# A change to a kernel

A Trainium2 kernel in Tile. Each change is traced through the code before it is run; then its result is given, and at the end why.

## The inputs

From the reference program:

~~~python
D_MODEL = 1024
BATCH = 1
SEQ = 256
DEPTH = 2
N_MIXERS = 4
HEADS_PER_GROUP = 4
GROUP_WIDTH = D_MODEL // N_MIXERS
HD = GROUP_WIDTH // HEADS_PER_GROUP
MIX_WIDTH = N_MIXERS * GROUP_WIDTH
NSA_HEADS = HEADS_PER_GROUP
NSA_CMP_LEN = 32
NSA_CMP_STRIDE = 16
NSA_CMP_HIDDEN = 4 * HD
NSA_SEL_LEN = 64
NSA_TOPK = 16
NSA_WINDOW = 512
DIFF_HEADS = HEADS_PER_GROUP
DIFF_QK_DIM = HD // 2
DIFF_V_DIM = HD
GLA_HEADS = HEADS_PER_GROUP
GLA_DK = HD // 2
GLA_DV = HD
GLA_GATE_RANK = 16
GLA_TAU = 16.0
HG_HEADS = HEADS_PER_GROUP
HG_DK = HD
HG_DV = HD
CHUNK = 64
Q_BLOCK = 128
D_FF = 7 * D_MODEL // 2
N_EXPERTS = 8
TOP_K = 2
D_FF_EXPERT = 7 * D_MODEL // 2
PLE_DIM = 256
EPS = 1e-6
NEG = -1e30
BIG = 1e30
IN_COLS = sum(IN_SPLITS)
kernel_name = 'hybrid_nsa_diff_gla_hgrn2_moe_block'
~~~

The reference program's inputs, by name, type and shape:

~~~text
x: float32 [1, 256, 1024]
p: float32 [2, 1, 256, 256]
norm_attn: float32 [2, 1024]
w_in: float32 [2, 1024, 3228]
w_out: float32 [2, 1024, 1024]
nsa_cmp_pos: float32 [2, 2, 32, 64]
nsa_cmp_w1: float32 [2, 2, 2048, 256]
nsa_cmp_w2: float32 [2, 2, 256, 64]
nsa_qk_gain: float32 [2, 4, 64]
diff_qk_gain: float32 [2, 2, 32]
diff_lambda: float32 [2, 4, 32]
diff_norm: float32 [2, 64]
gla_w_gate2: float32 [2, 16, 128]
gla_b_gate: float32 [2, 128]
gla_norm: float32 [2, 64]
hgrn_lb_logits: float32 [2, 256]
hgrn_norm: float32 [2, 64]
norm_ffn: float32 [2, 1024]
ffn_w_gate: float32 [1, 1024, 3584]
ffn_w_up: float32 [1, 1024, 3584]
ffn_w_down: float32 [1, 3584, 1024]
moe_router: float32 [1, 1024, 8]
moe_w_gate: float32 [1, 8, 1024, 3584]
moe_w_up: float32 [1, 8, 1024, 3584]
moe_w_down: float32 [1, 8, 3584, 1024]
ple_norm: float32 [2, 1024]
ple_w_gate: float32 [2, 1024, 1024]
ple_w_proj: float32 [2, 256, 1024]
~~~

## The kernel

This version passes the check below. Parts that the changes do not touch are left out, as marked.

~~~python
import math
from bisect import bisect
from contextlib import ExitStack, contextmanager
import numpy as np
import concourse.bass as bass
import concourse.tile as tile
from concourse import mybir
from concourse._compat import with_exitstack
F32 = mybir.dt.float32
F32R = mybir.dt.float32r
BF16 = mybir.dt.bfloat16
U8 = mybir.dt.uint8
I32 = mybir.dt.int32
U32 = mybir.dt.uint32
AF = mybir.ActivationFunctionType
ALU = mybir.AluOpType
AX = mybir.AxisListType
P = 128
D = 1024
NK = D // P
DEPTH = 2
EPS = 1e-6
NEG = -1e30
N_EXP = 8
NB = 7
RAW = 2048
PAR = {}
_o = 0
for _n, _w in (("lam", 128), ("dn", 64), ("gn", 64), ("rn", 64), ("lb", 512), ("cg", 6), ("pos", 32),
               ("w2", 256), ("wg2", 128), ("router", 64)):
    PAR[_n] = slice(_o, _o + _w)
    _o += _w
NPAR = _o
CF = {}
_o = 0
for _n, _w in (("ident", 128), ("esel", 3 * 10), ("rsel", 3 * 128), ("sel", 64), ("dup", 256), ("hm2", 2),
               ("hm4", 4), ("hm2m", 2), ("hm4m", 4), ("hm4s", 4), ("valid", 2), ("iota", 128), ("iota8", 8)):
    CF[_n] = slice(_o, _o + _w)
    _o += _w
NCF = _o
CB = {}
_o = 0
for _n, _w in (("ident", 128), ("causal", 128), ("cmp", 64), ("tri", 128), ("ones", 128), ("bd", 256)):
    CB[_n] = slice(_o, _o + _w)
    _o += _w
NCB = _o
TURNS = (((0, 0), (0, 1), (0, 2), (0, 3), (1, 3), (1, 0), (1, 1), (1, 2)),
         ((0, 0), (0, 1), (0, 2), (1, 0), (1, 1), (1, 2), (0, 3), (1, 3)))
W = (50.0, 58.0, 34.0, 18.0)
LEVELS = (256, 128, 64, 32, 16, 8, 4, 2)
@with_exitstack
def decoder_trunk(ctx: ExitStack, tc: tile.TileContext, A, out, stop=None, tap=None):
    nc = tc.nc
    sb = ctx.enter_context(tc.tile_pool(name="sb", bufs=1))
    ps = ctx.enter_context(tc.tile_pool(name="ps", bufs=1, space=bass.MemoryType.PSUM))
    dr = ctx.enter_context(tc.tile_pool(name="dr", bufs=1, space=bass.MemoryType.DRAM))
    BUFS = {"raw": 3, "hi": 2, "lo": 2, "x": 2, "g": 1, "par": 1, "sm": 20, "sm2": 4, "d": 2, "c": 4, "e": 2}
    MIXER = {"A2": (4, 2048), "S1": (4, 1024), "A1": (2, 1024), "k2": (3, 2048), "ll": (2, 3168), "q": (5, 4096),
             "x": (2, 8192), "S8": (4, 8192), "k1": (3, 1024), "at": (6, 1024), "F1": (1, 1024), "tc": (1, 4608),
             "Vt": (1, 7168), "mix": (1, 8192)}
    FFN = ({"S1": (14, 1024), "hi+": (2, 8192), "lo+": (2, 8192), "raw+": (6, 8192), "S8": (2, 8192),
            "S2": (4, 2048)},
           {"hi+": (1, 8192), "lo+": (1, 8192), "S8": (2, 8192), "raw+": (9, 8192), "S1": (4, 1024),
            "S2": (6, 2048)})
    count = [0]
    turn = {}
    phase = {}
    @contextmanager
    def phase_pool(name, bufs):
        with tc.tile_pool(name=name, bufs=1, reuse_waits="tile") as pool:
            for tag, (n, size) in bufs.items():
                count[0] += 1
                pool.tile([P, size // 4], F32, name=f"{tag}_{count[0]}", tag=tag, bufs=n)
            phase.update(pool=pool, bufs={tag: n for tag, (n, _) in bufs.items()})
            turn.update(hi=0, lo=0)
            yield
            phase.clear()
    def T(tag, shape, dt=F32, keep=False):
        count[0] += 1
        name = f"{tag}_{count[0]}"
        if phase and tag + "+" in phase["bufs"] and not keep:
            n = BUFS[tag] + phase["bufs"][tag + "+"]
            turn[tag] = (turn.get(tag, -1) + 1) % n
            if turn[tag] >= BUFS[tag]:
                return phase["pool"].tile(shape, dt, name=name, tag=tag + "+", bufs=n - BUFS[tag])
        if tag in BUFS and not (phase and tag in phase["bufs"]):
            return sb.tile(shape, dt, name=name, tag=tag, bufs=BUFS[tag])
        return phase["pool"].tile(shape, dt, name=name, tag=tag, bufs=phase["bufs"][tag])
    def PS(tag, shape, dt=F32):
        count[0] += 1
        return ps.tile(shape, dt, name=f"p{tag}_{count[0]}", tag="p" + tag, bufs=BUFS[tag])
    V, S, G, PE = nc.vector, nc.scalar, nc.gpsimd, nc.tensor
    def f(ap):
        return ap.bitcast(F32)
    def act_copy(o, i, scale=1.0):
        return S.activation(o, i, AF.Copy, scale=scale)
    plan = []
    def plan_layer(i):
        c = A["win_c"][i]
        t = A["win_t"][i]
        plan.extend((t[0], t[1], c[0], c[1], c[2]))
        plan.extend(A["cmp_w1"][i, t] for t in range(4))
        plan.extend((c[3], c[4], c[5]))
        plan.extend(t[n] for n in range(2, 8))
        plan.extend(A["w_out"][i, t] for t in range(4))
        ends.append(len(plan))
        plan.extend((A["p"][i], A["ple_proj"][i]))
        if i == 0:
            for f2 in range(12):
                plan.extend((A["ffn_gu"][2 * f2], A["ffn_gu"][2 * f2 + 1], A["ffn_dn"][f2]))
            plan.extend(A["ffn_gu"][f] for f in range(24, 28))
            plan.extend((A["ffn_dn"][12], A["ffn_dn"][13]))
        else:
            gu = [(e, b) for e in range(N_EXP) for b in range(NB)]
            for n, (e, b) in enumerate(gu):
                plan.extend(A["moe_gu"][e, b, t] for t in range(4))
                if n:
                    e1, b1 = gu[n - 1]
                    plan.extend(A["moe_dn"][e1, 2 * b1 + t] for t in range(2))
            plan.extend(A["moe_dn"][N_EXP - 1, 2 * (NB - 1) + t] for t in range(2))
        plan.extend(A["ple_gate"][i, t] for t in range(4))
        ends.append(len(plan))
    ends = []
    for i in range(DEPTH):
        plan_layer(i)
    ring = []
    at = [0, 0]
    def load_next():
        if at[0] < len(plan):
            src = plan[at[0]]
            n = src.shape[1]
            t = T("raw", [P, RAW], keep=bisect(ends, at[0]) != bisect(ends, at[1]))
            nc.sync.dma_start(t[:, :n], src)
            ring.append(t[:, :n])
            at[0] += 1
    def pop():
        while at[0] < min(at[1] + BUFS["raw"] + phase["bufs"].get("raw+", 0) - 1, len(plan)) or at[0] <= at[1]:
            load_next()
        at[1] += 1
        return ring.pop(0)
    last = {}
    def split(x, o_hi, o_lo, note=True):
        a = act_copy(o_hi, x)
        b = V.tensor_tensor(o_lo, x, f(o_hi), op=ALU.subtract)
        if note:
            last.update(act=a, dve=b)
        return a, b
    ready = []
    fence = {}
    def ahead(n, parts=2):
        ready.extend([pop_split(parts) for _ in range(n)])
    def hold():
        fence.update(last)
    def follow(ins, before):
        tc.add_manual_dep(ins.ins, before.ins.name,
                          mybir.DependencyInfo(mybir.DependencyClass.NoSync, mybir.DependencyReason.DATA),
                          reason="order")
    def after(ins, eng):
        if eng in fence:
            follow(ins, fence[eng])
    @contextmanager
    def in_order():
        line.append(None)
        yield
        line.clear()
    line = []
    def pe(ins):
        if line:
            if line[0]:
                follow(ins, line[0])
            line[0] = ins
    def pop_split(parts=2):
        if ready:
            return ready.pop(0)
        r = pop()
        n = r.shape[1]
        hi, lo = T("hi", [P, RAW], F32R)[:, :n], T("lo", [P, RAW], F32R)[:, :n]
        for c in range(0, n, n // parts):
            cs = slice(c, c + n // parts)
            a, b = split(r[:, cs], hi[:, cs], lo[:, cs], False)
            after(a, "act")
            after(b, "dve")
        return hi, lo
    def mm3(o, lh, ll, rh, rl, start, stop):
        pe(PE.matmul(o, lh, rh, start=start, stop=False))
        pe(PE.matmul(o, lh, rl, start=False, stop=False))
        pe(PE.matmul(o, ll, rh, start=False, stop=stop))
    def mm(o, l, r, start=True, stop=True):
        pe(PE.matmul(o, l, r, start=start, stop=stop, skip_group_check=True))
    h = sb.tile([P, 2, D], F32, name="h")
    cf = sb.tile([P, NCF], F32, name="cf")
    nc.sync.dma_start(h[:, 0, :], A["x"][0])
    nc.sync.dma_start(cf[:, :P], A["const_f"][:, :P])
    one = sb.tile([P, 1], F32, name="one")
    V.memset(one, 1.0)
    ident = cf[:, CF["ident"]]
    def transpose(o, i):
        pe(PE.transpose(o, i, ident[:i.shape[0], :i.shape[0]]))
    mhalf = sb.tile([P, 8], F32, name="mhalf")
    V.memset(mhalf, -0.5)
    def rstd(ss, n, w):
        r = T("sm", [P, w])
        V.tensor_scalar(r[:n], ss[:n], EPS, None, op0=ALU.add)
        G.tensor_tensor(r[:n], r[:n], mhalf[:n, :w], op=ALU.pow)
        return r
    def gain_row(name, i):
        g = T("g", [P, D])
        src = A[name]
        nc.scalar.dma_start(g, bass.AP(tensor=src.tensor, offset=src.offset + i * D, ap=[[0, P], [1, D]]))
        return g
    def norm(g, cn, x, t):
        ss = T("sm", [P, 2])
        for q in range(2):
            cols = slice(q * 512, (q + 1) * 512)
            S.activation(cn[:, t, cols], h[:, t, cols], AF.Square, scale=1.0 / 32.0, accum_out=ss[:, q:q + 1])
        rs = T("sm", [P, 1])
        V.scalar_tensor_tensor(rs, ss[:, 0:1], EPS, ss[:, 1:2], op0=ALU.add, op1=ALU.add)
        G.tensor_tensor(rs, rs, mhalf[:, :1], op=ALU.pow)
        for q in range(2):
            cols = slice(q * 512, (q + 1) * 512)
            V.scalar_tensor_tensor(cn[:, t, cols], h[:, t, cols], rs, g[:, cols], op0=ALU.mult, op1=ALU.mult)
            transposed(cn, t, q, *x)
    def two():
        return T("x", [P, NK, 256], F32R), T("x", [P, NK, 256], F32R)
    def transposed(x, t, q, xh, xl):
        pt = PS("e", [P, 4, P])
        for c in range(4):
            transpose(pt[:, c, :], x[:, t, (4 * q + c) * P:(4 * q + c + 1) * P])
        split(pt, xh[:, 4 * q:4 * q + 4, t * P:(t + 1) * P], xl[:, 4 * q:4 * q + 4, t * P:(t + 1) * P])
    g_next = gain_row("norm_attn", 0)
    nc.sync.dma_start(h[:, 1, :], A["x"][1])
    cb = sb.tile([P, NCB], BF16, name="cb")
    msk = sb.tile([P, 7, 64], U8, name="msk")
    identb = cb[:, CB["ident"]]
    def consts(first):
        if first:
            nc.scalar.dma_start(cf[:, P:], A["const_f"][:, P:])
            nc.scalar.dma_start(cb, A["const_b"])
        n = 9 * P + (7 * 64 if first else 0)
        tf = T("S8", [P, 9 * P + 7 * 64])[:, :n]
        nc.scalar.dma_start(tf, A["const_t"][:, :n])
        tcat = T("tc", [P, 9 * P], F32R)
        G.tensor_copy(tcat, tf[:, :9 * P])
        if first:
            G.tensor_copy(msk.rearrange("p a b -> p (a b)"), tf[:, 9 * P:])
        return tcat
    begun = {}
    def product_part(acc, q, xh, xl, w=None, ts=(0, 1)):
        wh, wl = [v.rearrange("p (k n) -> p k n", k=2) for v in w or pop_split()]
        for t in ts:
            for n in range(2):
                for kk in range(2):
                    k = 2 * q + kk
                    begun[id(acc[t][n])] = begun.get(id(acc[t][n]), 0) + 1
                    mm3(acc[t][n], xh[:, k, t * P:(t + 1) * P], xl[:, k, t * P:(t + 1) * P],
                        wh[:, kk, n * 512:(n + 1) * 512], wl[:, kk, n * 512:(n + 1) * 512],
                        begun[id(acc[t][n])] == 1, begun[id(acc[t][n])] == NK)
                yield 1.3
    def now(stream):
        while True:
            try:
                next(stream)
            except StopIteration as e:
                return e.value
    def weave(*streams):
        left = {n: [g, 0.0, total] for n, (g, total) in enumerate(streams)}
        values = [None] * len(streams)
        while left:
            for n in sorted(left, key=lambda n: left[n][1] / left[n][2]):
                try:
                    w = next(left[n][0])
                except StopIteration as e:
                    values[n] = e.value
                    del left[n]
                    break
                if w:
                    left[n][1] += w
                    break
            else:
                raise RuntimeError("the streams wait for each other")
        return values
    def mixers(i, g_attn):
        lam_init = 0.8 - 0.6 * math.exp(-0.3 * i)
        par = T("par", [P, NPAR])
        if i == 0:
            load_next()
            load_next()
        nc.scalar.dma_start(par, A["params"][i])
        tcat = consts(i == 0)
        cg = par[:, PAR["cg"]]
        cn = T("S8", [P, 2, D])
        xh, xl = two()
        ahead(2)
        for t in range(2):
            norm(g_attn, cn, (xh, xl), t)
        if i:
            follow(S.preload_act_table_set(ACT_SET), last["act"])
        Vt = T("Vt", [P, 2, 896])
        mix = T("mix", [P, 2, D])
        v_slc, v_win, d_v, g_v, r_i = 0, 64, 128, 384, 640
        dup = cf[:, CF["dup"]]
        def t_group():
            acc = [PS("d", [P, 424]) for _ in range(2)]
            for q in range(2):
                yield from t_part(acc, q, (0, 1))
            return acc
        def t_part(acc, q, ts, w=None):
            wh, wl = [v.rearrange("p (k n) -> p k n", k=4) for v in w or pop_split()]
            for kk in range(4):
                for t in ts:
                    k = 4 * q + kk
                    mm3(acc[t], xh[:, k, t * P:(t + 1) * P], xl[:, k, t * P:(t + 1) * P],
                        wh[:, kk, :], wl[:, kk, :], k == 0, k == NK - 1)
                yield 0.55 * len(ts)
        def c_pair():
            wh, wl = pop_split()
            wh = wh.rearrange("p (k n) -> p k n", k=NK)
            wl = wl.rearrange("p (k n) -> p k n", k=NK)
            o = PS("d", [P, 2, 256])
            for c in range(2):
                for k in range(NK):
                    mm3(o[:, c, :], wh[:, k, c * P:(c + 1) * P], wl[:, k, c * P:(c + 1) * P],
                        xh[:, k, :], xl[:, k, :], k == 0, k == NK - 1)
                    if k % 4 == 3:
                        yield 1.3
            return o
        gz = T("S8", [P, 2, 2, 396])
        z, ls = gz[:, 0], gz[:, 1]
        gl = T("sm2", [P, 2, 16])
        acc = [PS("d", [P, 424]) for _ in range(2)]
        w = [pop_split() for _ in range(2)]
        for t in range(2):
            for q in range(2):
                now(t_part(acc, q, (t,), w[q]))
            V.tensor_copy(gl[:, t, :], acc[t][:, 268:284])
            act_copy(z[:, t, :268], acc[t][:, :268])
# ... lines 337 to 343 left out
        pst = PS("c", [P, 2, 10])
        o = now(c_pair())
        sq = T("S1", [P, 256])
        S.activation(sq, o[:, 0, :], AF.Square)
        sqs = [sq]
        kn = T("S1", [P, 256])
        V.tensor_scalar(kn, o[:, 0, :], cg[:, 1:2], None, op0=ALU.mult)
        kv = T("S1", [P, 256])
        act_copy(kv, o[:, 1, :])
        o = now(c_pair())
        sq = T("A2", [P, 2, 256])
        S.activation(sq, o, AF.Square)
# ... lines 356 to 363 left out
        G.tensor_tensor(rk, rk, mhalf[:, 0:1].unsqueeze(1).to_broadcast([P, 2, 10]), op=ALU.pow)
        pt = PS("c", [10, 256])
        for t in range(2):
            transpose(pt[:, t * P:(t + 1) * P], rk[:, t, :])
        rst = T("S1", [10, 256])
        V.tensor_copy(rst, pt)
        pr = PS("c", [P, 256])
        mm(pr, rsel[:, :P], rst)
# ... lines 372 to 385 left out
        def spread(dst, src, m, n):
            V.tensor_tensor(dst, src.unsqueeze(1).to_broadcast([P, n, 256]),
                            m.unsqueeze(2).to_broadcast([P, n, 256]), op=ALU.mult)
# ... lines 389 to 405 left out
        pd = PS("e", [P, 2, 256])
# ... lines 407 to 432 left out
        S.activation(sg, pht, AF.Exp, scale=-1.0)
# ... lines 434 to 456 left out
        S.activation(kcT, pkc, AF.Copy, scale=cg[:, 2:3])
        glr = T("S1", [17, 256])
        G.memset(glr, 1.0)
        pt = PS("c", [P, 256])
# ... lines 461 to 468 left out
        S.activation(ls, ls, AF.Exp, scale=-1.0)
        S.activation(ls, ls, AF.Ln, bias=one)
# ... lines 471 to 493 left out
        def finish(m, t, po):
            osl = mix[:, t, m * 256:(m + 1) * 256].rearrange("p (h d) -> p h d", d=64)
            s2 = T("F1", [P, 4, 64])
            S.activation(s2, po, AF.Square, scale=0.125)
            ss = T("sm", [P, 4])
            V.tensor_reduce(ss, s2, axis=AX.X, op=ALU.add)
            rs = rstd(ss, P, 4)
            if m == 1:
                V.tensor_tensor(osl, po, ngain.unsqueeze(1).to_broadcast([P, 4, 64]), op=ALU.mult)
            else:
                V.tensor_tensor(osl, po, osl, op=ALU.mult)
            V.tensor_tensor(osl, osl, rs.unsqueeze(2).to_broadcast([P, 4, 64]), op=ALU.mult)
        ngain = T("sm2", [P, 64])
        S.mul(ngain, par[:, PAR["dn"]], 1.0 - lam_init)
        def scores(qs, heads, t, ka):
            o = PS("c", [P, len(heads), (t + 1) * P])
            for a, hd in enumerate(heads):
                mm(o[:, a, :], qs[:, hd, t * P:(t + 1) * P], ka[:, :(t + 1) * P], True, False)
                mm(o[:, a, t * P:], identb, cb[:, CB["causal"]], False, True)
            return o
# ... lines 514 to 526 left out
        def turned(t, p, on_act):
            n = p.shape[1]
            pt = PS("c", [P, n, t + 1, P])
            for a in range(n):
                for kb in range(t + 1):
                    transpose(pt[:, a, kb, :], p[:, a, kb * P:(kb + 1) * P])
            s = T("A2", [P, n, t + 1, P])
            if on_act:
                act_copy(s, pt)
            else:
                V.tensor_copy(s, pt)
            return s
        def weighted(po, s, vof):
            for a in range(s.shape[1]):
                for kb in range(s.shape[2]):
                    mm(po[:, a, :], s[:, a, kb, :], vof(a, kb), kb == 0, kb == s.shape[2] - 1)
# ... lines 543 to 581 left out
        def differential(t, c, hs):
# ... lines 583 to 585 left out
            W = T("A1", [P, n, (t + 1) * P])
# ... lines 587 to 610 left out
        def halves(ap, B):
            return ap.rearrange("p (b s r) -> p b s r", s=2, r=B // 2)
        def decays(c):
            src = slice(268, 396) if c == 0 else slice((c - 1) * P, c * P)
            E = T("S8", [P, 8, 256])
# ... lines 616 to 635 left out
        def head_pair(E, q, d):
            Z = T("S8", [P, 2, 8, P])
# ... lines 638 to 644 left out
            for t in range(2):
                V.tensor_tensor(at_[t], ident.unsqueeze(1).to_broadcast([P, 2, P]),
                                d[:, t, :].unsqueeze(2).to_broadcast([P, 2, P]), op=ALU.mult)
                for ns in ((7, 6, 5, 4), (3, 2, 1)):
# ... lines 649 to 651 left out
                    for j, n in enumerate(ns):
                        B = LEVELS[n]
# ... lines 654 to 662 left out
            return at_
        def linear_out(m, at4, vcol, ts=(0, 1)):
            for t in ts:
                po = PS("e", [P, 4, 64])
                for a in range(4):
                    at_ = at4[a // 2]
                    vs = slice(vcol + a * 64, vcol + a * 64 + 64)
                    if t:
                        mm(po[:, a, :], at_[2][:, a % 2, :], Vt[:, 0, vs], True, False)
                    mm(po[:, a, :], at_[t][:, a % 2, :], Vt[:, t, vs], t == 0, True)
                finish(m, t, po)
                yield 1.5
        done = set()
        dq = [T("q", [P, 4, 256]) for _ in range(2)]
        qg, qr = T("q", [P, 4, 256]), T("q", [P, 4, 256])
        kg, self_g = T("k1", [P, 1, 256]), T("k1", [P, 256])
        d0 = T("sm", [P, 2, 8])
        rd = []
        def dense():
            rd.append((yield from queries(4, mgd, cf[:, CF["hm4m"]], 32.0 ** -0.5, dq)))
            done.add("dq")
            o = yield from c_pair()
            V.tensor_copy(kg[:, 0, :], o[:, 0, :])
            spread(qg, o[:, 1, :], cf[:, CF["hm4s"]], 4)
            V.scalar_tensor_tensor(self_g, o[:, 1, :], 32.0 ** -0.5, kg[:, 0, :], op0=ALU.mult, op1=ALU.mult)
            done.add("g")
            o = yield from c_pair()
            for c in range(2):
                spread(qr[:, 2 * c:2 * c + 2, :], o[:, c, :], hm2, 2)
            self_r = T("A2", [P, 2, 256])
            act_copy(self_r, o)
            G.tensor_tensor(self_r, self_r, kr, op=ALU.mult)
            pd0 = PS("c", [P, 2, 8])
            for t in range(2):
                tk = slice(t * P, (t + 1) * P)
                mm(pd0[:, t, :4], self_g[:, tk], hm4)
                for c in range(2):
                    mm(pd0[:, t, 4 + 2 * c:6 + 2 * c], self_r[:, c, tk], hm2)
            V.tensor_copy(d0, pd0)
            done.add("r")
            acc = yield from t_group()
            for t in range(2):
                act_copy(Vt[:, t, 140:564], acc[t])
            done.add("T1")
            acc = yield from t_group()
            for t in range(2):
                act_copy(Vt[:, t, 564:640], acc[t][:, :76])
                act_copy(Vt[:, t, 640:732], acc[t][:, 332:])
                silu(mix[:, t, 512:768], acc[t][:, 76:332])
            gain(2, "gn")
            done.add("T2")
            acc = yield from t_group()
            for t in range(2):
                act_copy(Vt[:, t, 732:], acc[t][:, :164])
                silu(mix[:, t, 768:], acc[t][:, 164:420])
            gain(3, "rn")
            done.add("dense")
        def silu(o, x):
            S.activation(o, x, AF.Exp, scale=-1.0)
            G.tensor_scalar(o, o, 1.0, None, op0=ALU.add)
            V.reciprocal(o, o)
            V.tensor_tensor(o, o, x, op=ALU.mult)
        def gain(m, nm):
            sl = mix[:, :, m * 256:(m + 1) * 256].rearrange("p t (h d) -> p t h d", d=64)
            G.tensor_tensor(sl, sl, par[:, PAR[nm]].unsqueeze(1).unsqueeze(1).to_broadcast([P, 2, 4, 64]),
                            op=ALU.mult)
        def softmaxes():
            units = [(nsa, 0, br, vc, (0, 1, 2, 3)) for br, vc in ((0, v_slc), (1, v_win))]
            units += [(nsa, 1, br, vc, hs) for br, vc in ((0, v_slc), (1, v_win)) for hs in ((0, 1), (2, 3))]
            units += [(nsa_cmp, t) for t in range(2)]
            units += [(differential, 0, c, (0, 1)) for c in range(2)]
            units += [(differential, 1, c, (a,)) for c in range(2) for a in range(2)]
            going = []
            for n in range(len(units) + 2):
                if n < len(units):
                    u = units[n]
                    if u[0] is differential:
                        yield from need("dq")
                        yield from need("T1")
                    going.append(u[0](*u[1:]))
                for w in sorted(going[max(0, n - 2):n + 1], key=going.index, reverse=True):
                    yield next(w)
            done.add("softmaxes")
        def linear():
            yield from need("g")
            E = yield from decays(0)
            yield from need("r")
            a0 = yield from head_pair(E, qg[:, 0:2, :], d0[:, :, 0:2])
            a1 = yield from head_pair(E, qg[:, 2:4, :], d0[:, :, 2:4])
            E = yield from decays(1)
            yield from need("T2")
            yield from linear_out(2, (a0, a1), g_v)
            done.add("gla")
            a0 = yield from head_pair(E, qr[:, 0:2, :], d0[:, :, 4:6])
            E = yield from decays(2)
            a1 = yield from head_pair(E, qr[:, 2:4, :], d0[:, :, 6:8])
            return a0, a1
        def need(what):
            while what not in done:
                yield 0
        mh, ml, oacc = [], [], []
        def turn_part(q, t):
            pt = PS("d", [P, 2, P])
            for c in range(2):
                transpose(pt[:, c, :], mix[:, t, (2 * q + c) * P:(2 * q + c + 1) * P])
            ks, tk = slice(2 * q, 2 * q + 2), slice(t * P, (t + 1) * P)
            split(pt, mh[0][:, ks, tk], ml[0][:, ks, tk])
        def project(q):
            for t in range(2):
                turn_part(q, t)
            return product_part(oacc, q, mh[0], ml[0])
        def outputs():
            yield from need("softmaxes")
            yield from need("dense")
            mh.append(T("x", [P, NK, 256], F32R))
            ml.append(T("x", [P, NK, 256], F32R))
            oacc.extend([PS("c", [P, 512]) for _ in range(2)] for _ in range(2))
            yield from project(0)
            yield from project(1)
            yield from need("gla")
            yield from project(2)
        g_ffn = gain_row("norm_ffn", i)
        _, _, (a0, a1), _ = weave((dense(), W[0]), (softmaxes(), W[1]), (linear(), W[2]), (outputs(), W[3]))
        w = pop_split()
        for t in range(2):
            now(linear_out(3, (a0, a1), r_i, (t,)))
            turn_part(3, t)
            now(product_part(oacc, 3, mh[0], ml[0], w, (t,)))
        if tap:
            tap(i, "mix", mix)
        return par, g_ffn, oacc
    def layer(i, g_attn):
        with phase_pool(f"mixers{i}", MIXER):
            given = mixers(i, g_attn)
        with phase_pool(f"ffn{i}", FFN[i]):
            return feed_forward(i, *given)
    def feed_forward(i, par, g_ffn, acc):
        ahead((3, 2)[i], 4)
        pTh, pTl = [v.rearrange("p (k n) -> p k n", k=2) for v in pop_split()]
        wh, wl = pop_split()
        wh = wh.rearrange("p (k n) -> p k n", k=2)
        wl = wl.rearrange("p (k n) -> p k n", k=2)
        cn, pp = T("S8", [P, 2, D]), T("S8", [P, 2, D])
        xh, xl = two()
        for t in range(2):
            add_to_h(acc, t)
            norm(g_ffn, cn, (xh, xl), t)
            for n in range(2):
                o = PS("d", [P, 512])
                for k in range(2):
                    mm3(o, pTh[:, k, t * P:(t + 1) * P], pTl[:, k, t * P:(t + 1) * P],
                        wh[:, k, n * 512:(n + 1) * 512], wl[:, k, n * 512:(n + 1) * 512], k == 0, k == 1)
                act_copy(pp[:, t, n * 512:(n + 1) * 512], o)
        hold()
        ahead(2)
        if tap:
            tap(i, "h1", h)
        g_ple = gain_row("ple_norm", i)
        if i == 0:
            acc = ffn(xh, xl)
        else:
            acc = None
            moe(cn, xh, xl, par)
        cn = T("S8", [P, 2, D])
        xh, xl = two()
        ahead((2, 1)[i])
        for t in range(2):
            if acc:
                add_to_h(acc, t)
            norm(g_ple, cn, (xh, xl), t)
            if t == 0:
                hold()
        if tap:
            tap(i, "h2", h)
        g_attn = gain_row("norm_attn", i + 1) if i + 1 < DEPTH else None
        acc = [[PS("c", [P, 512]) for _ in range(2)] for _ in range(2)]
        w = [pop_split() for _ in range(4)]
        with in_order():
            for t, q in TURNS[i]:
                now(product_part(acc, q, xh, xl, w[q], (t,)))
        for t in range(2):
            for n in range(2):
                cols = slice(n * 512, (n + 1) * 512)
                gs = T("S2", [P, 512])
                S.activation(gs, acc[t][n], AF.Sigmoid)
                V.tensor_tensor(gs, gs, pp[:, t, cols], op=ALU.mult)
                V.tensor_tensor(h[:, t, cols], h[:, t, cols], gs, op=ALU.add)
                if i + 1 == DEPTH:
                    nc.sync.dma_start(out[t][:, cols], h[:, t, cols])
        if tap:
            tap(i, "h3", h)
        return g_attn
    def add_to_h(acc, t):
        for n in range(2):
            hs = h[:, t, n * 512:(n + 1) * 512]
            V.tensor_tensor(hs, hs, acc[t][n], op=ALU.add)
    def lower_bound(par):
        l0, l1 = par[:, PAR["lb"]][:, :256], par[:, PAR["lb"]][:, 256:]
        m, p0, lb = (T("S1", [P, 256]) for _ in range(3))
        V.tensor_tensor(m, l0, l1, op=ALU.max)
        V.tensor_tensor(p0, l0, m, op=ALU.subtract)
        S.activation(p0, p0, AF.Exp)
        V.tensor_tensor(lb, l1, m, op=ALU.subtract)
        S.activation(lb, lb, AF.Exp)
# ... lines 867 to 872 left out
        return lb
    def ffn(xh, xl):
        acc = [[PS("c", [P, 512]) for _ in range(2)] for _ in range(2)]
        pend = []
        def down(n, turns=None):
            w = [[v.rearrange("p (k n) -> p k n", k=2) for v in pop_split()] for _ in range(n)]
            u = [pend.pop(0) for _ in range(2 * n)]
            for t, j in turns or [(t, j) for t in range(2) for j in range(2 * n)]:
                hh, hl = u[j]
                wh, wl = w[j // 2]
                for n in range(2):
                    mm3(acc[t][n], hh[:, t * P:(t + 1) * P], hl[:, t * P:(t + 1) * P],
                        wh[:, j % 2, n * 512:(n + 1) * 512], wl[:, j % 2, n * 512:(n + 1) * 512],
                        done[t] == 0, done[t] == 27)
                done[t] += 1
        done = [0, 0]
        def gate_up():
            wh, wl = pop_split()
            wh = wh.rearrange("p (g k n) -> p g k n", g=2, k=NK)
            wl = wl.rearrange("p (g k n) -> p g k n", g=2, k=NK)
            o = PS("d", [P, 2, 256])
            for g in range(2):
                for k in range(NK):
                    mm3(o[:, g, :], wh[:, g, k, :], wl[:, g, k, :], xh[:, k, :], xl[:, k, :],
                        k == 0, k == NK - 1)
            s = T("S1", [P, 256])
            S.activation(s, o[:, 0, :], AF.Silu)
            V.tensor_tensor(s, s, o[:, 1, :], op=ALU.mult)
            hh, hl = T("S1", [P, 256], F32R), T("S1", [P, 256], F32R)
            split(s, hh, hl)
            pend.append((hh, hl))
        for f2 in range(12):
            gate_up()
# ... lines 906 to 914 left out
    def moe(cn, xh, xl, par):
        r2 = T("S1", [P, NK, 16], F32R)
        rt = par[:, PAR["router"]].rearrange("p (k e) -> p k e", e=8)
        split(rt, r2[:, :, :8], r2[:, :, 8:])
        pr = PS("e", [16, 256])
        for k in range(NK):
            for n, x in enumerate((xh, xl)):
                mm(pr, r2[:, k, :], x[:, k, :], k + n == 0, k + n == NK)
        prs = T("S1", [16, 256])
        act_copy(prs, pr)
        pl = PS("e", [P, 2, 16])
        for t in range(2):
            transpose(pl[:, t, :], prs[:, t * P:(t + 1) * P])
        lg = sb.tile([P, 2, 8], F32, name="lg")
# ... lines 929 to 931 left out
        mx = sb.tile([P, 2, 8], F32, name="mx")
        ix = sb.tile([P, 2, 8], U32, name="ix")
        ixf = sb.tile([P, 2, 8], F32, name="ixf")
        wt = sb.tile([P, 2, 2], F32, name="wt")
        comb = sb.tile([P, 2, 8], F32, name="comb")
        oh = sb.tile([P, 2, 2, 8], F32, name="oh")
        pos = sb.tile([P, 2, 8], F32, name="pos")
        iota8 = cf[:, CF["iota8"]]
        for t in range(2):
            V.max(mx[:, t, :], lg[:, t, :])
            V.max_index(ix[:, t, :], mx[:, t, :], lg[:, t, :])
        V.tensor_copy(ixf, ix)
        V.tensor_tensor(oh, iota8.unsqueeze(1).unsqueeze(1).to_broadcast([P, 2, 2, 8]),
                        ixf[:, :, :2].unsqueeze(3).to_broadcast([P, 2, 2, 8]), op=ALU.is_equal)
        ohb = sb.tile([P, 2, 8], BF16, name="ohb")
# ... lines 947 to 956 left out
        most = sb.tile([P, 1], F32, name="most")
        V.tensor_reduce(most, pp[:, 2, :], axis=AX.X, op=ALU.max)
        over = sb.tile([P, 1], I32, name="over")
        V.tensor_scalar(over, most, float(P), None, op0=ALU.is_gt)
        iota = cf[:, CF["iota"]]
        def weights():
            V.tensor_tensor(wt[:, :, 1], mx[:, :, 1], mx[:, :, 0], op=ALU.subtract)
            S.activation(wt[:, :, 1], wt[:, :, 1], AF.Exp)
            V.tensor_scalar(wt[:, :, 0], wt[:, :, 1], 1.0, None, op0=ALU.add)
            V.reciprocal(wt[:, :, 0], wt[:, :, 0])
            V.tensor_tensor(wt[:, :, 1], wt[:, :, 1], wt[:, :, 0], op=ALU.mult)
            for t in range(2):
                V.tensor_scalar(comb[:, t, :], oh[:, t, 0, :], wt[:, t, 0:1], None, op0=ALU.mult)
                V.scalar_tensor_tensor(comb[:, t, :], oh[:, t, 1, :], wt[:, t, 1:2], comb[:, t, :],
                                       op0=ALU.mult, op1=ALU.add)
# ... lines 972 to 992 left out
        hid, acc = {}, {}
# ... lines 994 to 1029 left out
        def scatter(e):
            st = sel.pop(e)
            y = []
            for n in range(2):
                y.append((T("S2", [P, 512], F32R), T("S2", [P, 512], F32R)))
                split(acc[e][n], *y[n])
            for t in range(2):
                for n in range(2):
                    o = PS("e", [P, 512])
                    mm(o, st[:, t, :], y[n][0], True, False)
                    mm(o, st[:, t, :], y[n][1], False, True)
                    hs = h[:, t, n * 512:(n + 1) * 512]
                    V.scalar_tensor_tensor(hs, o, comb[:, t, e:e + 1], hs, op0=ALU.mult, op1=ALU.add)
        weights()
        spill(cn, pos, comb, over)
        last = None
        for e in range(N_EXP):
            for b in range(NB):
                if e == 0 and b == 0:
                    gather(0)
                    hold()
                if b == 4 and e + 1 < N_EXP:
                    gather(e + 1)
                gate_up(e, b)
                if last is not None:
                    down(*last)
                last = (e, b)
        down(*last)
    def spill(cn, pos, comb, over):
        iota = cf[:, CF["iota"]]
        rv = nc.values_load(over[0:1, 0:1], min_val=0, max_val=1)
        with tc.If(rv > 0):
            pd = dr.tile([N_EXP, P, 4], F32, name="slots")
            pk = sb.tile([P, N_EXP, 4], F32, name="pk")
# ... lines 1064 to 1067 left out
            with tc.For_i(0, N_EXP, 1) as e:
                pc = T("sm", [P, 1, 4])
                nc.sync.dma_start(pc, pd[bass.ds(e, 1)].rearrange("e p c -> p e c"))
                pc = pc[:, 0, :]
                s = T("S1", [P, 2, P])
                for t in range(2):
                    V.tensor_scalar(s[:, t, :], iota, float(P), pc[:, t:t + 1], op0=ALU.add, op1=ALU.is_equal)
                xg = T("x", [P, NK, P])
                for q in range(2):
                    o = PS("e", [P, 4, P])
                    for c in range(4):
                        cc = slice((4 * q + c) * P, (4 * q + c + 1) * P)
                        for t in range(2):
                            mm(o[:, c, :], cn[:, t, cc], s[:, t, :], t == 0, t == 1)
                    act_copy(xg[:, 4 * q:4 * q + 4, :], o)
                po = PS("e", [P, 2, P])
                for t in range(2):
                    transpose(po[:, t, :], s[:, t, :])
                sT = T("S1", [P, 2, P])
                act_copy(sT, po)
                acc = [PS("d", [P, 512]) for _ in range(2)]
                for b in range(NB):
                    o = [PS("c", [P, 512]) for _ in range(2)]
                    for g in range(2):
                        for k in range(NK):
                            w = T("S2", [P, 512])
                            nc.sync.dma_start(w, A["moe_gu"][bass.ds(e, 1), b, 2 * g + k // 4, :,
                                                             k % 4 * 512:(k % 4 + 1) * 512]
                                              .rearrange("e p n -> (e p) n"))
                            mm(o[g], xg[:, k, :], w, k == 0, k == NK - 1)
                    sl = T("S2", [P, 512])
                    S.activation(sl, o[0], AF.Silu)
                    V.tensor_tensor(sl, sl, o[1], op=ALU.mult)
                    pt = PS("e", [P, 4, P])
                    for c in range(4):
                        transpose(pt[:, c, :], sl[:, c * P:(c + 1) * P])
                    hT = T("S2", [P, 4, P])
                    act_copy(hT, pt)
                    for c in range(4):
                        for n in range(2):
                            w = T("S2", [P, 512])
                            m = 2 * (c % 2) + n
                            nc.sync.dma_start(w, A["moe_dn"][bass.ds(e, 1), 2 * b + c // 2, :,
                                                             m * 512:(m + 1) * 512]
                                              .rearrange("e p n -> (e p) n"))
                            mm(acc[n], hT[:, c, :], w, b == 0 and c == 0, b == NB - 1 and c == 3)
                y = T("x", [P, D])
                for n in range(2):
                    act_copy(y[:, n * 512:(n + 1) * 512], acc[n])
                for t in range(2):
                    for n in range(2):
                        o = PS("e", [P, 512])
                        mm(o, sT[:, t, :], y[:, n * 512:(n + 1) * 512])
                        hs = h[:, t, n * 512:(n + 1) * 512]
                        V.scalar_tensor_tensor(hs, o, pc[:, 2 + t:3 + t], hs, op0=ALU.mult, op1=ALU.add)
    ACT_SET = "natural_log_exp_and_others"
    S.preload_act_table_set(ACT_SET)
    g = g_next
    for i in range(DEPTH):
        g = layer(i, g)
T_COLS = ((2460, 2716), (640, 652), (1932, 1948), (448, 512), (576, 640), (1164, 1420), (1676, 1932),
          (1948, 2204), (2716, 2972), (2972, 3228))
C_COLS = ((384, 448), (512, 576), (256, 320), (320, 384), (908, 1164), (0, 256), (652, 908), (1548, 1676),
          (1420, 1548), (2204, 2460))
def _constants():
    r = np.arange(P)
    cf = np.zeros((P, NCF), np.float32)
    cf[:, CF["ident"]] = np.eye(P)
    esel = np.zeros((P, 3, 10), np.float32)
    rsel = np.zeros((P, 3, P), np.float32)
    row = 0
    for c, w in enumerate((64, 32, 32)):
# ... lines 1140 to 1165 left out
    for t in range(2):
        for n in range(15):
            ok[:, t, n] = 16 * n + 31 <= t * P + r
    ok[:, 0, 0] = True
    cb[:, CB["cmp"]] = np.where(ok, 0.0, NEG).reshape(P, 64)
    cb[:, CB["tri"]] = r[:, None] < r[None]
# ... lines 1172 to 1177 left out
    def seg(B, tok):
        t = np.zeros((P, P), np.float32)
        for i in range(P):
            g = tok + i
            mid = g // B * B + B // 2
            lo, up = (mid, g) if g >= mid else (g + 1, mid - 1)
            for s in range(max(lo - tok, 0), min(up - tok, P - 1) + 1):
                t[s, i] = 1.0
        return t
    tc_ = np.stack([seg(256, 0)] + [seg(B, 0) for B in LEVELS[1:]] + [seg(256, P)], 1)
    return cf, cb.astype(ml_dtypes.bfloat16), np.concatenate([tc_.reshape(P, -1), m.reshape(P, -1)], 1)
def _layout(x, p, norm_attn, w_in, w_out, nsa_cmp_pos, nsa_cmp_w1, nsa_cmp_w2, nsa_qk_gain, diff_qk_gain,
# ... lines 1190 to 1192 left out
    L = DEPTH
# ... lines 1194 to 1202 left out
    wc = np.concatenate([w_in[:, :, a:b] for a, b in C_COLS], -1)
    o["win_c"] = c(wc.reshape(L, NK, P, 6, 256).transpose(0, 3, 2, 1, 4).reshape(L, 6, P, RAW))
    def pairs(w):
        s = w.shape[:-2]
        return c(np.moveaxis(w.reshape(*s, w.shape[-2] // 256, 2, P, D), -3, -2).reshape(*s, -1, P, RAW))
    o["w_out"] = pairs(w_out)
    o["cmp_w1"] = c(nsa_cmp_w1.reshape(L, 2, 2, 8, P, 256).transpose(0, 1, 2, 4, 3, 5).reshape(L, 4, P, RAW))
    o["ple_gate"] = pairs(ple_w_gate)
    o["ple_proj"] = pairs(ple_w_proj).reshape(L, P, RAW)
    gu = np.stack([ffn_w_gate[0], ffn_w_up[0]])
    o["ffn_gu"] = c(gu.reshape(2, NK, P, 28, P).transpose(3, 2, 0, 1, 4).reshape(28, P, RAW))
    o["ffn_dn"] = pairs(ffn_w_down[0])
    mg = np.empty((N_EXP, NB, 2, 2, P, 4, 512), moe_w_gate.dtype)
    for g, w in enumerate((moe_w_gate[0], moe_w_up[0])):
        mg[:, :, g] = w.reshape(N_EXP, 2, 4, P, NB, 512).transpose(0, 4, 1, 3, 2, 5)
    o["moe_gu"] = mg.reshape(N_EXP, NB, 4, P, RAW)
    o["moe_dn"] = pairs(moe_w_down[0])
    par = np.zeros((L, P, NPAR), x.dtype)
# ... lines 1221 to 1241 left out
def kernel(**inputs):
# ... lines 1243 to 1247 left out
    for name, a in ins.items():
        arrays[f"in_{name}_dram"] = a
        args[name] = nc.dram_tensor(f"in_{name}_dram", a.shape, mybir.dt.from_np(a.dtype),
                                    kind="ExternalInput").ap()
    out = nc.dram_tensor("out_0_dram", (2, P, D), F32, kind="ExternalOutput").ap()
# ... lines 1253 to 1257 left out
~~~

## The check

Each version is built for the chip and then run in the instruction-level simulator with its race detector on. The run must end, and the outputs must be finite and agree with the reference within bounds. A version can fail by a data race, a semaphore race, a deadlock, NaN or inf, wrong values, a read of memory that it has not written, or a refusal by the build. The simulator fills memory that was never written with NaN and refuses most reads of bytes that still belong to an earlier tile. Tile gives a tile its slot at its first write; tiles of one tag take their slots in the order in which the code first writes them, while other ready work may be reordered; a deadlock over slots is found when the kernel is built.

## Change 1, to the kernel above

~~~diff
--- before.py
+++ after.py
@@ -56,10 +56,10 @@
     dr = ctx.enter_context(tc.tile_pool(name="dr", bufs=1, space=bass.MemoryType.DRAM))
     BUFS = {"raw": 3, "hi": 2, "lo": 2, "x": 2, "g": 1, "par": 1, "sm": 20, "sm2": 4, "d": 2, "c": 4, "e": 2}
     MIXER = {"A2": (4, 2048), "S1": (4, 1024), "A1": (2, 1024), "k2": (3, 2048), "ll": (2, 3168), "q": (5, 4096),
-             "x": (2, 8192), "S8": (4, 8192), "k1": (3, 1024), "at": (6, 1024), "F1": (1, 1024), "tc": (1, 4608),
+             "mx": (2, 4096), "S8": (4, 8192), "k1": (3, 1024), "at": (6, 1024), "F1": (1, 1024), "tc": (1, 4608),
              "Vt": (1, 7168), "mix": (1, 8192)}
-    FFN = ({"S1": (14, 1024), "hi+": (2, 8192), "lo+": (2, 8192), "raw+": (6, 8192), "S8": (2, 8192),
-            "S2": (4, 2048)},
+    FFN = ({"S1": (14, 1024), "hi+": (2, 8192), "lo+": (2, 8192), "raw+": (4, 8192), "S8": (2, 8192),
+            "S2": (4, 2048), "x": (2, 8192)},
            {"hi+": (1, 8192), "lo+": (1, 8192), "S8": (2, 8192), "raw+": (9, 8192), "S1": (4, 1024),
             "S2": (6, 2048)})
     count = [0]
@@ -83,7 +83,7 @@
             turn[tag] = (turn.get(tag, -1) + 1) % n
             if turn[tag] >= BUFS[tag]:
                 return phase["pool"].tile(shape, dt, name=name, tag=tag + "+", bufs=n - BUFS[tag])
-        if tag in BUFS and not (phase and tag in phase["bufs"]):
+        if tag in BUFS and (keep or not (phase and tag in phase["bufs"])):
             return sb.tile(shape, dt, name=name, tag=tag, bufs=BUFS[tag])
         return phase["pool"].tile(shape, dt, name=name, tag=tag, bufs=phase["bufs"][tag])
     def PS(tag, shape, dt=F32):
@@ -147,8 +147,8 @@
         return a, b
     ready = []
     fence = {}
-    def ahead(n, parts=2):
-        ready.extend([pop_split(parts) for _ in range(n)])
+    def ahead(n, parts=2, keep=False):
+        ready.extend([pop_split(parts, keep) for _ in range(n)])
     def hold():
         fence.update(last)
     def follow(ins, before):
@@ -169,12 +169,12 @@
             if line[0]:
                 follow(ins, line[0])
             line[0] = ins
-    def pop_split(parts=2):
+    def pop_split(parts=2, keep=False):
         if ready:
             return ready.pop(0)
         r = pop()
         n = r.shape[1]
-        hi, lo = T("hi", [P, RAW], F32R)[:, :n], T("lo", [P, RAW], F32R)[:, :n]
+        hi, lo = T("hi", [P, RAW], F32R, keep)[:, :n], T("lo", [P, RAW], F32R, keep)[:, :n]
         for c in range(0, n, n // parts):
             cs = slice(c, c + n // parts)
             a, b = split(r[:, cs], hi[:, cs], lo[:, cs], False)
@@ -220,8 +220,8 @@
             cols = slice(q * 512, (q + 1) * 512)
             V.scalar_tensor_tensor(cn[:, t, cols], h[:, t, cols], rs, g[:, cols], op0=ALU.mult, op1=ALU.mult)
             transposed(cn, t, q, *x)
-    def two():
-        return T("x", [P, NK, 256], F32R), T("x", [P, NK, 256], F32R)
+    def two(keep=False):
+        return T("x", [P, NK, 256], F32R, keep), T("x", [P, NK, 256], F32R, keep)
     def transposed(x, t, q, xh, xl):
         pt = PS("e", [P, 4, P])
         for c in range(4):
@@ -245,12 +245,12 @@
             G.tensor_copy(msk.rearrange("p a b -> p (a b)"), tf[:, 9 * P:])
         return tcat
     begun = {}
-    def product_part(acc, q, xh, xl, w=None, ts=(0, 1)):
+    def product_part(acc, q, xh, xl, w=None, ts=(0, 1), k0=0):
         wh, wl = [v.rearrange("p (k n) -> p k n", k=2) for v in w or pop_split()]
         for t in ts:
             for n in range(2):
                 for kk in range(2):
-                    k = 2 * q + kk
+                    k = 2 * q + kk - k0
                     begun[id(acc[t][n])] = begun.get(id(acc[t][n]), 0) + 1
                     mm3(acc[t][n], xh[:, k, t * P:(t + 1) * P], xl[:, k, t * P:(t + 1) * P],
                         wh[:, kk, n * 512:(n + 1) * 512], wl[:, kk, n * 512:(n + 1) * 512],
@@ -279,7 +279,14 @@
             else:
                 raise RuntimeError("the streams wait for each other")
         return values
-    def mixers(i, g_attn):
+    def first_norm(g):
+        cn = T("S8", [P, 2, D])
+        x = two(True)
+        ahead(2, keep=True)
+        for t in range(2):
+            norm(g, cn, x, t)
+        return x
+    def mixers(i, g_attn, x):
         lam_init = 0.8 - 0.6 * math.exp(-0.3 * i)
         par = T("par", [P, NPAR])
         if i == 0:
@@ -288,13 +295,9 @@
         nc.scalar.dma_start(par, A["params"][i])
         tcat = consts(i == 0)
         cg = par[:, PAR["cg"]]
-        cn = T("S8", [P, 2, D])
-        xh, xl = two()
-        ahead(2)
-        for t in range(2):
-            norm(g_attn, cn, (xh, xl), t)
-        if i:
-            follow(S.preload_act_table_set(ACT_SET), last["act"])
+        if i == 0:
+            x = first_norm(g_attn)
+        xh, xl = x
         Vt = T("Vt", [P, 2, 896])
         mix = T("mix", [P, 2, D])
         v_slc, v_win, d_v, g_v, r_i = 0, 64, 128, 384, 640
@@ -760,22 +763,23 @@
         def need(what):
             while what not in done:
                 yield 0
-        mh, ml, oacc = [], [], []
+        mx, oacc = {}, []
+        def turned_group(q):
+            mx[q] = T("mx", [P, 2, 2, 256], F32R)
         def turn_part(q, t):
             pt = PS("d", [P, 2, P])
             for c in range(2):
                 transpose(pt[:, c, :], mix[:, t, (2 * q + c) * P:(2 * q + c + 1) * P])
-            ks, tk = slice(2 * q, 2 * q + 2), slice(t * P, (t + 1) * P)
-            split(pt, mh[0][:, ks, tk], ml[0][:, ks, tk])
+            tk = slice(t * P, (t + 1) * P)
+            split(pt, mx[q][:, 0, :, tk], mx[q][:, 1, :, tk])
         def project(q):
+            turned_group(q)
             for t in range(2):
                 turn_part(q, t)
-            return product_part(oacc, q, mh[0], ml[0])
+            return product_part(oacc, q, mx[q][:, 0], mx[q][:, 1], k0=2 * q)
         def outputs():
             yield from need("softmaxes")
             yield from need("dense")
-            mh.append(T("x", [P, NK, 256], F32R))
-            ml.append(T("x", [P, NK, 256], F32R))
             oacc.extend([PS("c", [P, 512]) for _ in range(2)] for _ in range(2))
             yield from project(0)
             yield from project(1)
@@ -784,16 +788,17 @@
         g_ffn = gain_row("norm_ffn", i)
         _, _, (a0, a1), _ = weave((dense(), W[0]), (softmaxes(), W[1]), (linear(), W[2]), (outputs(), W[3]))
         w = pop_split()
+        turned_group(3)
         for t in range(2):
             now(linear_out(3, (a0, a1), r_i, (t,)))
             turn_part(3, t)
-            now(product_part(oacc, 3, mh[0], ml[0], w, (t,)))
+            now(product_part(oacc, 3, mx[3][:, 0], mx[3][:, 1], w, (t,), k0=6))
         if tap:
             tap(i, "mix", mix)
         return par, g_ffn, oacc
-    def layer(i, g_attn):
+    def layer(i, g_attn, x):
         with phase_pool(f"mixers{i}", MIXER):
-            given = mixers(i, g_attn)
+            given = mixers(i, g_attn, x)
         with phase_pool(f"ffn{i}", FFN[i]):
             return feed_forward(i, *given)
     def feed_forward(i, par, g_ffn, acc):
@@ -803,7 +808,7 @@
         wh = wh.rearrange("p (k n) -> p k n", k=2)
         wl = wl.rearrange("p (k n) -> p k n", k=2)
         cn, pp = T("S8", [P, 2, D]), T("S8", [P, 2, D])
-        xh, xl = two()
+        xh, xl = two(True)
         for t in range(2):
             add_to_h(acc, t)
             norm(g_ffn, cn, (xh, xl), t)
@@ -814,7 +819,7 @@
                         wh[:, k, n * 512:(n + 1) * 512], wl[:, k, n * 512:(n + 1) * 512], k == 0, k == 1)
                 act_copy(pp[:, t, n * 512:(n + 1) * 512], o)
         hold()
-        ahead(2)
+        ahead(2, 4)
         if tap:
             tap(i, "h1", h)
         g_ple = gain_row("ple_norm", i)
@@ -851,7 +856,10 @@
                     nc.sync.dma_start(out[t][:, cols], h[:, t, cols])
         if tap:
             tap(i, "h3", h)
-        return g_attn
+        if i + 1 < DEPTH:
+            x = first_norm(g_attn)
+            follow(S.preload_act_table_set(ACT_SET), last["act"])
+            return x
     def add_to_h(acc, t):
         for n in range(2):
             hs = h[:, t, n * 512:(n + 1) * 512]
@@ -1122,9 +1130,9 @@
                         V.scalar_tensor_tensor(hs, o, pc[:, 2 + t:3 + t], hs, op0=ALU.mult, op1=ALU.add)
     ACT_SET = "natural_log_exp_and_others"
     S.preload_act_table_set(ACT_SET)
-    g = g_next
+    x = None
     for i in range(DEPTH):
-        g = layer(i, g)
+        x = layer(i, g_next, x)
 T_COLS = ((2460, 2716), (640, 652), (1932, 1948), (448, 512), (576, 640), (1164, 1420), (1676, 1932),
           (1948, 2204), (2716, 2972), (2972, 3228))
 C_COLS = ((384, 448), (512, 576), (256, 320), (320, 384), (908, 1164), (0, 256), (652, 908), (1548, 1676),
~~~

### Trace

1. The hunks in order.
- MIXER drops tag "x" (2 × 8192) and gains "mx" (2 × 4096). FFN[0] cuts "raw+" from 6 to 4 slots and adds "x" (2 × 8192).
- `T`: `keep` now also forces the lasting `sb` pool where a phase has the same tag.
- `ahead`, `pop_split` and `two` carry `keep`. In `load_next`, `keep` still comes from `bisect`.
- `product_part` gains `k0`, subtracted from k.
- `first_norm` is new: an S8 tile, two kept x tiles, `ahead(2, keep=True)` and two norms. Layer 0 calls it in `mixers`; layer 1's call moves to the end of layer 0's `feed_forward`.
- `mh`/`ml` become one `mx[q]` tile per group, [P,2,2,256] F32R.
- `layer` and the driver loop pass x on. `feed_forward` uses `two(True)`, `ahead(2, 4)`, and returns x.

2. Space. FFN[0] was 14336+16384+16384+49152+16384+8192 = 120832 bytes. It is now 14336+16384+16384+32768+16384+8192+16384 = 120832. MIXER falls by 8192, so nothing grows.

3. Indices of the mx tiles. A [2,2,256] F32R tile is 4096 bytes, the slot size. For q=2, k0=4 gives k = 0,1; for the tail q=3, k0=6 gives k = 0,1. `turn_part` writes `mx[q][:, 0, :, tk]` and `[:, 1, :, tk]` from `pt` [P,2,P], so shapes match. `project(2)` takes group 0's slot, whose products come earlier in the same stream. In the tail, `turned_group(3)` precedes both `turn_part(3, t)`, and each t's columns are written before that t's product. This closes.

4. `begun` counts per accumulator, 1 to NK, independent of k, so start and stop are unchanged by `k0`.

5. The x tiles. Mixers of layer 0 hold both `sb` slots. `feed_forward` asks for `two(True)`, the same slots, after `dense` has read them. The PLE norm's `two()` goes to the phase's x in layer 0. `first_norm` then takes the `sb` slots after `ffn` has finished with xh, xl, and layer 1's mixers read them from a pool that stays open. FFN[1] has no "x", so it falls to `sb` and rotates. No cycle here.

6. S8 in FFN[0] has 2 slots: cn and pp, then the PLE cn on cn's slot, then `first_norm`'s cn on whichever slot comes free first. The last reader of pp is `V.tensor_tensor(gs, gs, pp[:, t, cols], ...)`, written before `first_norm`, and its inputs do not depend on the new cn. It closes.

7. The gain row and the table preload. `g_attn` is fetched before the PLE products and read only in `first_norm`; "g" has one slot, freed by the PLE norm. The preload follows `last["act"]`, the last split of `first_norm`. The returned x is not `None` where layer 1 uses it.

8. hi/lo: with `keep`, plan entries 70 and 71 go to `sb` slots, which outlive the phase. Is the raw data of later entries equally safe? This needs the plan indices.

9. Plan counts. Mixer part: 5+4+3+6+4 = 22, so `ends[0]` = 22. FFN part of layer 0: 2 + 36 + 4 + 2 + 4 = 48, so `ends[1]` = 70. Layer 1's mixer part ends at 92.

10. Loads in FFN[0]. The last mixer pop, at[1] = 21, loads up to index 22, since the bound is 21+3+0-1 = 23. Indices 23 to 69 are therefore loaded inside the FFN[0] phase, with `bisect` equal to 1 on both sides, so `keep` is false. That is 47 loads through `turn["raw"]` modulo 3+4 = 7. The first has turn 0 (no "raw+" existed earlier and only hi/lo are reset); the last has turn 46 % 7 = 4.

11. The pop of 69 loads while `at[0] < 69 + 6 = 75`. Indices 70 to 74 have `bisect` 2 against 1, so `keep` is true: they go to `sb` "raw" and the turn stays 4. This is the guard for data that outlives the phase. Part of `ffn` is left out, but the plan order and the four PLE weights consumed by `w` put at[1] at 70 on entry to `first_norm`, with `ready` empty.

12. `first_norm` inside FFN[0]: `ahead(2, keep=True)` pops 70 and 71. For 70, `at[0] < 76` makes `load_next` take index 75. Now `bisect(ends, 75)` = 2 and `bisect(ends, 70)` = 2, so `keep` is false although the phase is still FFN[0]. Turn becomes 5, which is ≥ 3, so the tile comes from `phase["pool"]`, tag "raw+". The pop of 71 loads index 76 with turn 6, again "raw+".
So `pop_split(..., keep)` protects hi/lo but `keep` never reaches `pop()`.

13. Who reads them? Entries 75 and 76 are the first two `cmp_w1` blocks, popped in layer 1's mixers. By then `with tc.tile_pool(...)` of ffn0 has exited and mixers1's pool is laid out over those bytes.
Assuming the same base and tag order, FFN[0] has S1 to 14336, hi+ to 30720, lo+ to 47104, raw+ to 79872. Turns 5 and 6 are slots 2 and 3, bytes 63488–79872. In MIXER, the tags before S8 total 55488, so S8 spans 55488–88256. Its second slot, 63680–71872, lies on entry 75 and its edge on 76.

14. Layer 1: S8's first tile is `tf`, the second is `gz`. `act_copy(z[:, t, :268], ...)` is written long before the split of 75. If the release of a "raw+" tile depends on all its accessors, with `reuse_waits="tile"`, z waits for the split of 75. That split needs hi and lo slots; MIXER has only the two in `sb`, held by 70 and 71, then 72, 73, 74. Entry 72's matmuls write `PS("d")`, whose two slots hold `acc` until the copies into z are done. So z waits for split(75), which waits for the matmuls of the earlier `c_pair` weights, which wait for the "d" slots, which wait for z: a cycle.

15. Could the pool instead be treated as free at exit? Then z and later S8 tiles overwrite weights still to be read, and the read of 75 meets another tile's bytes. Either way the version does not come through.

16. Weighing: x, mx, S8 and hi/lo hold. The prefetch in `first_norm` puts two layer-1 weights into a phase pool that closes before they are read. Since releases depend on accessors, the likeliest first symptom is a slot deadlock found at build; the alternative is a read of bytes owned by another tile.

Verdict before the run: it deadlocks (chance of passing: 8 in 100).

### Result

The version deadlocked.

~~~text
DeadlockException: Deadlock detected!
Tile g_1096_6579 (needed by I-6580, InstDMACopy from kernel.py::209) is waiting for a slot of tag 'g' of pool 'sb' (bufs=1); all of that tag's slots are held by g_791_5052.
Tile pd_726_4693 (needed by I-4694, InstMatmult from kernel.py::185) is waiting for a slot of tag 'pd' of pool 'ps' (bufs=2); all of that tag's slots are held by pd_720_4626, pd_721_4627.
Tile hi_745_4838 (needed by I-4840, InstActivation from kernel.py::96) is waiting for a slot of tag 'hi' of pool 'sb' (bufs=2); all of that tag's slots are held by hi_724_4687, hi_730_4748.
Tile raw_756_4944 (needed by I-4945, InstDMACopy from kernel.py::133) is waiting for a slot of tag 'raw' of pool 'sb' (bufs=3); all of that tag's slots are held by raw_675_4414, raw_754_4924, raw_755_4934.
If the tiles on a line above must be live at the same time, raise bufs= for their tag or give some of them another tag.
  line 1261, in kernel: with tile.TileContext(nc, schedule_with_timeline_sim=True) as tc:
~~~

## Trying a fix

Steps 12 and 14 found this: entries 75 and 76, loaded under "first_norm", sit in "raw+" of the closing pool. The copies that free pd_720 and pd_721 are stuck, so pd_726 waits, then hi_745 behind hi_724 and hi_730. Pass "keep" through "pop" to "load_next".

~~~diff
--- before.py
+++ after.py
@@ -126,15 +126,15 @@
     ring = []
     at = [0, 0]
-    def load_next():
+    def load_next(keep=False):
         if at[0] < len(plan):
             src = plan[at[0]]
             n = src.shape[1]
-            t = T("raw", [P, RAW], keep=bisect(ends, at[0]) != bisect(ends, at[1]))
+            t = T("raw", [P, RAW], keep=keep or bisect(ends, at[0]) != bisect(ends, at[1]))
             nc.sync.dma_start(t[:, :n], src)
             ring.append(t[:, :n])
             at[0] += 1
-    def pop():
+    def pop(keep=False):
         while at[0] < min(at[1] + BUFS["raw"] + phase["bufs"].get("raw+", 0) - 1, len(plan)) or at[0] <= at[1]:
-            load_next()
+            load_next(keep)
         at[1] += 1
         return ring.pop(0)
@@ -173,5 +173,5 @@
         if ready:
             return ready.pop(0)
-        r = pop()
+        r = pop(keep)
         n = r.shape[1]
         hi, lo = T("hi", [P, RAW], F32R, keep)[:, :n], T("lo", [P, RAW], F32R, keep)[:, :n]
~~~

Entries 75 and 76 now take "raw" slots of "sb", behind 70 to 74, so no unread weight remains in the FFN pool. The three slots then serve seven entries in turn; the passing kernel already queued 70 to 77 that way with its six "raw+" slots. No tile grows. The remaining risk is a second fault hidden by this one, in the left-out lines or the moved norm. Chance of passing: 86 in 100.

The patched version passed the check.

The run confirms that keeping entries 75 and 76 in `sb` removes the deadlock; the patched version was not run on a chip. The patch cures the fault. It gives up early loads: 75 and 76 now wait for the `raw` slots of 72 and 73. In the forecast, "queued 70 to 77" is wrong: with `at[0] < 69 + 8`, the passing kernel queued 70 to 76.

## Why change 1 failed

A tile of a later phase waits for the last use of any earlier tile on the same bytes. A block left in a phase pool and read after that phase closes therefore deadlocks where its read in turn waits for such a later tile; a block in `sb` does not share bytes with the next phase. The `bisect` test places a block in `sb` only while the entry being popped and the entry being loaded lie on opposite sides of a boundary in `ends`. Before the change nothing beyond entry 69 was popped inside the FFN[0] phase, so every later entry loaded there was kept.

On a chip. The build stops while the instructions are being ordered, so no program exists and nothing reaches a chip.

The trace in hindsight. Step 12 decided it, with the counts of steps 9 to 11: 47 loads, last turn 4, then turns 5 and 6. Recounted, they hold.



Step 13 assumed the tag order. Step 14's "That split needs hi and lo slots" rests on left-out lines; `raw_754` and `raw_755` are consecutive counts, so those pops are likely not split by `pop_split`. The result settles step 15's doubt for a deadlock.

To carry over. When work that pops a prefetch queue moves into an earlier phase, recompute for each moved pop which entry it loads and whether the keep test still places that entry in a pool that is open until the entry has been read.
